# A change to a kernel

A Trainium2 kernel in raw Bass for eight cores. Each change is traced through the code before it is run; then its result is given, and at the end why.

## The reference

~~~python
import math
import jax, jax.numpy as jnp
from jax import lax
import numpy as np
D_MODEL = 1024
BATCH = 8
SEQ = 2048
DEPTH = 4
DEC_BATCH = 128
DEC_SEQ = 8
PAST_LEN = 16384
PAGE_SIZE = 128
N_MIXERS = 2
POOL_WINDOWS = (2, 4, 8, 16)
POOL_GROUPS = len(POOL_WINDOWS)
POOL_GW = D_MODEL // POOL_GROUPS
POOL_MAXW = max(POOL_WINDOWS)
POOL_BUF = POOL_MAXW - 1
GLA_HEADS = 4
GLA_DK = D_MODEL // 2
GLA_DV = D_MODEL
GLA_DKH = GLA_DK // GLA_HEADS
GLA_DVH = GLA_DV // GLA_HEADS
GLA_GATE_RANK = 16
GLA_GATE_TEMP = 16.0
GLA_CHUNK = 32
GLA_IN = 2 * GLA_DK + 2 * GLA_DV + GLA_GATE_RANK
D_FF = ((8 * D_MODEL + 3 * 256 - 1) // (3 * 256)) * 256
N_POOL_LAYERS = (DEPTH + 1) // 2
N_GLA_LAYERS = DEPTH // 2
EPS = 1e-6
kernel_name = "pool_gla_hybrid_decoder_step"
def rmsnorm(x, g):
    xf = x.astype(jnp.float32)
    y = xf * lax.rsqrt(jnp.mean(xf * xf, axis=-1, keepdims=True) + EPS)
    return y.astype(x.dtype) * g
def swiglu(h, w1, w3, w2):
    return (jax.nn.silu(h @ w1) * (h @ w3)) @ w2
def pool_mixer(u, ctx, pos, w_pool, scale):
    B, T, D = u.shape
    ext = jnp.concatenate([jnp.zeros((B, 1, D), u.dtype), ctx.astype(u.dtype), u], axis=1)
    cs = jnp.cumsum(ext.astype(jnp.float32), axis=1)
    lag = jnp.concatenate(
        [cs[:, POOL_MAXW - w:POOL_MAXW - w + T, g * POOL_GW:(g + 1) * POOL_GW]
         for g, w in enumerate(POOL_WINDOWS)], axis=-1)
    sums = (cs[:, POOL_MAXW:] - lag).reshape(B, T, POOL_GROUPS, POOL_GW)
    wins = jnp.array(POOL_WINDOWS, dtype=jnp.int32)
    counts = jnp.minimum(pos[:, None] + 1, wins[None, :]).astype(jnp.float32)
    pooled = sums / counts[None, :, :, None]
    diff = (pooled - u.astype(jnp.float32).reshape(B, T, POOL_GROUPS, POOL_GW)).astype(u.dtype)
    y = jnp.einsum('btgc,gcd->btgd', diff, w_pool).reshape(B, T, D) * scale
    new_ctx = ext[:, -POOL_BUF:]
    return y, new_ctx
def gla_recurrence(q, k, v, log_a, S0):
    B, T, H, _ = q.shape
    C = min(GLA_CHUNK, T)
    n = -(-T // C)
    pad = n * C - T
    def prep(t):
        t = jnp.pad(t.astype(jnp.float32), ((0, 0), (0, pad), (0, 0), (0, 0)))
        return t.reshape(B, n, C, H, t.shape[-1]).transpose(1, 0, 3, 2, 4)
    qs, ks, vs, gs = prep(q), prep(k), prep(v), prep(log_a)
    mask = jnp.tril(jnp.ones((C, C), dtype=bool))[:, :, None]
    def step(S, inp):
        qc, kc, vc, gc = inp
        b = jnp.cumsum(gc, axis=2)
        diff = b[:, :, :, None, :] - b[:, :, None, :, :]
        decay = jnp.exp(jnp.where(mask, diff, -jnp.inf))
        A = jnp.einsum('bhid,bhjd,bhijd->bhij', qc, kc, decay)
        o = jnp.einsum('bhij,bhjv->bhiv', A, vc) + jnp.einsum('bhid,bhdv->bhiv', qc * jnp.exp(b), S)
        b_last = b[:, :, -1:, :]
        S_new = jnp.exp(b_last[:, :, 0, :, None]) * S + jnp.einsum('bhjd,bhjv->bhdv', kc * jnp.exp(b_last - b), vc)
        return S_new, o
    S_fin, os_ = lax.scan(step, S0.astype(jnp.float32), (qs, ks, vs, gs))
    o = os_.transpose(1, 0, 3, 2, 4).reshape(B, n * C, H, -1)[:, :T]
    return o, S_fin
def gla_mixer(u, S0, w_in, w_a2, b_a, norm_w, w_o):
    B, T, _ = u.shape
    proj = u @ w_in
    q = proj[..., :GLA_DK].reshape(B, T, GLA_HEADS, GLA_DKH) * (GLA_DKH ** -0.5)
    k = proj[..., GLA_DK:2 * GLA_DK].reshape(B, T, GLA_HEADS, GLA_DKH)
    v = proj[..., 2 * GLA_DK:2 * GLA_DK + GLA_DV].reshape(B, T, GLA_HEADS, GLA_DVH)
    r = proj[..., 2 * GLA_DK + GLA_DV:2 * GLA_DK + 2 * GLA_DV]
    a_low = proj[..., 2 * GLA_DK + 2 * GLA_DV:]
    log_a = (jax.nn.log_sigmoid((a_low @ w_a2 + b_a).astype(jnp.float32)) / GLA_GATE_TEMP)
    log_a = log_a.reshape(B, T, GLA_HEADS, GLA_DKH)
    o, S = gla_recurrence(q, k, v, log_a, S0)
    o = o * lax.rsqrt(jnp.mean(o * o, axis=-1, keepdims=True) + EPS)
    o = o.astype(u.dtype) * norm_w.reshape(GLA_HEADS, GLA_DVH)
    o = o.reshape(B, T, GLA_DV) * jax.nn.silu(r)
    return o @ w_o, S.astype(S0.dtype)
def trunk(x, pool_ctx, gla_S, pos, norm_mix, norm_ffn, norm_final, pool_w, pool_scale,
          gla_w_in, gla_w_a2, gla_b_a, gla_norm, gla_w_o, ffn_w1, ffn_w3, ffn_w2):
    new_pool, new_gla = [], []
    for i in range(DEPTH):
        h = rmsnorm(x, norm_mix[i])
        j = i // N_MIXERS
        if i % N_MIXERS == 0:
            y, c = pool_mixer(h, pool_ctx[j], pos, pool_w[j], pool_scale[j])
            new_pool.append(c)
        else:
            y, S = gla_mixer(h, gla_S[j], gla_w_in[j], gla_w_a2[j], gla_b_a[j], gla_norm[j], gla_w_o[j])
            new_gla.append(S)
        x = x + y
        x = x + swiglu(rmsnorm(x, norm_ffn[i]), ffn_w1[i], ffn_w3[i], ffn_w2[i])
    return rmsnorm(x, norm_final), jnp.stack(new_pool), jnp.stack(new_gla)
def setup_inputs(seed: int = 0) -> dict:
    key = jax.random.key(seed)
    ks = jax.random.split(key, 20)
    f32 = jnp.float32
    nrm = lambda k, shape, s: jax.random.normal(k, shape, f32) * s
    return {
        "x_prompt": nrm(ks[0], (BATCH, SEQ, D_MODEL), 1.0),
        "x_sample": nrm(ks[1], (DEC_BATCH, DEC_SEQ, D_MODEL), 1.0),
        "state_pool": nrm(ks[2], (N_POOL_LAYERS, DEC_BATCH, POOL_BUF, D_MODEL), 1.0),
        "state_gla": nrm(ks[3], (N_GLA_LAYERS, DEC_BATCH, GLA_HEADS, GLA_DKH, GLA_DVH), 0.3),
        "norm_mix": 1.0 + nrm(ks[4], (DEPTH, D_MODEL), 0.02),
        "norm_ffn": 1.0 + nrm(ks[5], (DEPTH, D_MODEL), 0.02),
        "norm_final": 1.0 + nrm(ks[6], (D_MODEL,), 0.02),
        "pool_w": nrm(ks[7], (N_POOL_LAYERS, POOL_GROUPS, POOL_GW, POOL_GW), POOL_GW ** -0.5),
        "pool_scale": 1.0 + nrm(ks[8], (N_POOL_LAYERS, D_MODEL), 0.1),
        "gla_w_in": nrm(ks[9], (N_GLA_LAYERS, D_MODEL, GLA_IN), D_MODEL ** -0.5),
        "gla_w_a2": nrm(ks[10], (N_GLA_LAYERS, GLA_GATE_RANK, GLA_DK), GLA_GATE_RANK ** -0.5),
        "gla_b_a": nrm(ks[11], (N_GLA_LAYERS, GLA_DK), 0.1),
        "gla_norm": 1.0 + nrm(ks[12], (N_GLA_LAYERS, GLA_DV), 0.02),
        "gla_w_o": nrm(ks[13], (N_GLA_LAYERS, GLA_DV, D_MODEL), GLA_DV ** -0.5),
        "ffn_w1": nrm(ks[14], (DEPTH, D_MODEL, D_FF), D_MODEL ** -0.5),
        "ffn_w3": nrm(ks[15], (DEPTH, D_MODEL, D_FF), D_MODEL ** -0.5),
        "ffn_w2": nrm(ks[16], (DEPTH, D_FF, D_MODEL), D_FF ** -0.5),
    }
def reference(x_prompt, x_sample, state_pool, state_gla, norm_mix, norm_ffn, norm_final, pool_w, pool_scale,
              gla_w_in, gla_w_a2, gla_b_a, gla_norm, gla_w_o, ffn_w1, ffn_w3, ffn_w2):
    B, T = x_prompt.shape[0], x_prompt.shape[1]
    Bs, Ts = x_sample.shape[0], x_sample.shape[1]
    pos_prompt = jnp.arange(T, dtype=jnp.int32)
    pos_sample = PAST_LEN + jnp.arange(Ts, dtype=jnp.int32)
    pool0 = jnp.zeros((N_POOL_LAYERS, B, POOL_BUF, D_MODEL), x_prompt.dtype)
    gla0 = jnp.zeros((N_GLA_LAYERS, B, GLA_HEADS, GLA_DKH, GLA_DVH), jnp.float32)
    y_prompt, new_pool_prompt, new_gla_prompt = trunk(
        x_prompt, pool0, gla0, pos_prompt, norm_mix, norm_ffn, norm_final, pool_w, pool_scale,
        gla_w_in, gla_w_a2, gla_b_a, gla_norm, gla_w_o, ffn_w1, ffn_w3, ffn_w2)
    y_sample, new_pool_sample, new_gla_sample = trunk(
        x_sample, state_pool, state_gla, pos_sample, norm_mix, norm_ffn, norm_final, pool_w, pool_scale,
        gla_w_in, gla_w_a2, gla_b_a, gla_norm, gla_w_o, ffn_w1, ffn_w3, ffn_w2)
    return (y_prompt, y_sample, new_pool_prompt, new_gla_prompt, new_pool_sample, new_gla_sample)
~~~

## The kernel

This version passes the check below. Parts that the changes do not touch are left out, as marked.

~~~python
import contextlib
import collections
import numpy as np
import concourse.bass as bass
import concourse.mybir as mybir
from concourse.bass_utils import run_bass_kernel_spmd
F32 = mybir.dt.float32
BF16 = mybir.dt.bfloat16
AF = mybir.ActivationFunctionType
ALU = mybir.AluOpType
D = 1024
NC8 = 8
NCH = 8
# ... lines 14 to 16 left out
NT = SEQ + NSS * TS
# ... lines 18 to 21 left out
STS = [(0, 512), (512, 512), (1024, 512), (1536, 512), (2048, 128)]
SAMPLE = 4
# ... lines 24 to 27 left out
V_MIX = 0
# ... lines 29 to 33 left out
C_ID = 0
# ... lines 35 to 37 left out
C_IC = 400
NCONST = 460
# ... lines 40 to 42 left out
class Prog:
# ... lines 44 to 51 left out
        self.at = {e: 0.0 for e in self.ENGS}
# ... lines 53 to 57 left out
    def regions(ap):
# ... lines 59 to 77 left out
        if inner_s != 1 or nouter > 64:
            hi = f0 + sum((c - 1) * abs(s) for s, c in free) + 1
# ... lines 80 to 86 left out
        return ap.tensor.name.startswith("ps")
# ... lines 88 to 95 left out
        for lo, hi in ranges:
# ... lines 97 to 113 left out
    def add(self, eng, fn, reads=(), writes=(), is_dma=False, extra=(), took=0.3):
# ... lines 115 to 203 left out
    def finalize(self, nc, stack):
# ... lines 205 to 242 left out
        for ins in allins:
# ... lines 244 to 259 left out
            for k, (sem, val, d) in need_d.items():
# ... lines 261 to 263 left out
                ins.waits.append((sem, val))
# ... lines 265 to 268 left out
            for d in sorted(need_e.values(), key=lambda x: -x.uid):
                if known[d.eng] >= d.semval:
                    continue
                ins.waits.append((self.esem[d.eng], d.semval))
# ... lines 273 to 301 left out
class Step:
    __slots__ = ("fn", "need", "give", "urgent", "lane", "seq", "cells")
    def __init__(self, fn, need=(), give=(), urgent=False, lane=0):
        self.fn = fn
        self.urgent = urgent
        self.need = tuple(need)
        self.give = tuple(give)
        self.lane = lane
        self.seq = None
        self.cells = None
# ... lines 312 to 322 left out
class Ring:
# ... lines 324 to 334 left out
    def pump(self, most=None):
# ... lines 336 to 338 left out
        while most != 0 and self.free and self.todo:
            s = self.free.popleft()
            key, load = self.todo.popleft()
            self.held[key] = (s, load(s))
            most = most - 1 if most is not None else None
    def view(self, key):
        if self.still and key not in self.held:
            load = [f for k, f in self.todo if k == key][0]
# ... lines 347 to 351 left out
    def done(self, key):
        if self.still:
            return
        s, _ = self.held.pop(key)
# ... lines 356 to 360 left out
        for _ in range(k):
# ... lines 362 to 371 left out
def merge(P, banks, rings, counts, main, groups, slack, behind):
# ... lines 373 to 408 left out
    while True:
# ... lines 410 to 423 left out
        if heads:
# ... lines 425 to 429 left out
            if pick is None:
# ... lines 431 to 435 left out
                if cand:
                    t, _, s = min(cand)
# ... lines 438 to 446 left out
def build_program():
# ... lines 448 to 474 left out
    with stack:
        def sb(name, shape, dt):
            return stack.enter_context(nc.sbuf_tensor(name, list(shape), dt))
        xT = sb("xT", [128, NCH, NT], F32)
        hT = sb("hT", [128, NCH, NT], BF16)
# ... lines 480 to 485 left out
        cst = sb("cst", [128, NCONST], F32)
        smk = sb("smk", [128, NSCAN], BF16)
        idb = sb("idb", [128, 128], BF16)
# ... lines 489 to 498 left out
        class Area:
            def __init__(self, at):
                self.at = at
            def take(self, nbytes):
                r = self.at
                self.at += (nbytes + 127) // 128 * 128
                assert self.at <= ARENA_BYTES, self.at
                return r
            def f(self, n):
                o = self.take(4 * n)
                return arena[:, o // 4: o // 4 + n]
            def b(self, n):
                o = self.take(2 * n)
                return arena_b[:, o // 2: o // 2 + n]
# ... lines 513 to 519 left out
        def mm(out, lhsT, rhs, start=True, stop=True):
            k = many(rhs) * (4 if rhs.dtype == F32 else 1)
            return P.add("pe", lambda e: e.matmul(out, lhsT, rhs, start=start, stop=stop),
                         reads=[lhsT, rhs], writes=[out], took=max(k, 128) / 2400.0 + 0.003)
# ... lines 524 to 539 left out
        def tt(eng, out, in0, in1, op):
            return P.add(eng, lambda e: e.tensor_tensor(out, in0, in1, op), reads=[in0, in1], writes=[out],
                         took=dve_us(many(out)))
# ... lines 543 to 546 left out
        def stt(out, in0, scalar, in1, op0, op1):
            reads = [in0, in1] + ([] if isinstance(scalar, (int, float)) else [scalar])
            return P.add("dve", lambda e: e.scalar_tensor_tensor(out, in0, scalar, in1, op0, op1),
                         reads=reads, writes=[out], took=dve_us(many(out)) + 0.03)
        def scan(out, data0, data1, initial, op0, op1):
            reads = [data0, data1] + ([] if isinstance(initial, (int, float)) else [initial])
            return P.add("dve", lambda e: e.tensor_tensor_scan(out, data0, data1, initial, op0, op1),
                         reads=reads, writes=[out], took=dve_us(2 * many(out)))
        def cp(eng, out, in_):
            if eng == "act":
                return act(out, in_, AF.Copy)
            return P.add(eng, lambda e: e.tensor_copy(out, in_), reads=[in_], writes=[out], took=dve_us(many(out)))
        def memset(eng, out, val):
            return P.add(eng, lambda e: e.memset(out, val), writes=[out], took=dve_us(many(out)))
# ... lines 561 to 566 left out
        def vcol(base, idx):
            return vecs[:, base + idx: base + idx + 1]
# ... lines 569 to 572 left out
        ident = cst[:, C_ID:C_ID + 128]
# ... lines 574 to 586 left out
        def plan_ffn(p, l):
# ... lines 588 to 591 left out
            def rows(c0, g, m):
                def load(s):
                    v = s[:, 0:g * 256].rearrange("p (k n) -> p k n", k=g)
                    dma("pool", v, w2[l][c0 * 128:(c0 + g) * 128, m * 128:(m + 2) * 128]
                        .rearrange("(k p) n -> p k n", p=128))
                    return v
                return load
            def wide(c0, i):
                def load(s):
                    v = s.rearrange("p (k n) -> p k n", k=2)
                    dma("pool", v, w2[l][(c0 + 2 * i) * 128:(c0 + 2 * i + 2) * 128, :]
                        .rearrange("(k p) n -> p k n", p=128))
                    return v
# ... lines 605 to 615 left out
        def plan_gla(p, j):
            wi = w_in[j].rearrange("(k p) n -> p k n", p=128)
            def qk(h):
                def load(s):
                    v = s.rearrange("p (a k n) -> p a k n", a=2, k=8)
                    for a in range(2):
                        dma("pool", v[:, a], wi[:, :, a * 512 + h * 128:a * 512 + (h + 1) * 128])
                    return v
                return load
            def vr(h, base):
                def load(s):
                    v = s.rearrange("p (k n) -> p k n", k=8)
                    dma("pool", v, wi[:, :, base + h * 256:base + (h + 1) * 256])
                    return v
                return load
            def wo(h):
                def load(s):
                    v = s.rearrange("p (k n) -> p k n", k=2)
                    dma("pool", v, w_o[j][h * 256:(h + 1) * 256, :].rearrange("(k p) n -> p k n", p=128))
                    return v
                return load
# ... lines 637 to 641 left out
        def plan_pool(j):
            def load(s):
                v = s.rearrange("p (g k n) -> p g k n", g=4, k=2)
                dma("pool", v, pool_w[j].rearrange("g (k p) n -> p g k n", p=128))
                return v
            gring.plan(("pw", j), load)
        rsn = Count()
        counts = [rsn]
        def norm_stat_steps(t, got, need=(), lane=0):
            t0, n = STS[t]
            def sq(c):
                act(hT[:, c:c + 2, t0:t0 + n], xT[:, c:c + 2, t0:t0 + n], AF.Square, scale=1.0 / 32.0)
            def ones(cs):
                for c in cs:
                    mm(got["b"][:, 0:n], onesb[:, :], hT[:, c, t0:t0 + n], start=(c == 0), stop=(c == NCH - 1))
            def s2():
                got["b"] = banks.get()
                ones(range(0, 4))
            def s3():
                ones(range(4, 8))
                rs = rstd[rsn.next() % 2 if lane == 0 else lane % 2]
                act(rs[:, 0:n], got["b"][:, 0:n], AF.Ln, bias=EPS)
                act(rs[:, 0:n], rs[:, 0:n], AF.Exp, scale=-0.5)
                banks.put(got["b"])
                got["rs"] = rs
            return [Step(lambda c=c: sq(c), [("xm",) + k[1:] + (c + 1,) for k in need], lane=lane) for c in (0, 2, 4, 6)] + [
                Step(s2, lane=lane), Step(s3, lane=lane)]
        def weave(body, tail):
            at = len(body) - 4
            out = body[:at + 2]
            for i in range(2):
                out += [tail[i], body[at + 2 + i]]
            return out + tail[2:]
        def norm_steps(t, gbase, need=(), give=(), lane=0):
            t0, n = STS[t]
            got = {"rs": rstd[0]}
            def apply(cs):
                for c in cs:
                    stt(hT[:, c, t0:t0 + n], xT[:, c, t0:t0 + n], vcol(gbase, c), got["rs"][:, 0:n],
                        ALU.mult, ALU.mult)
            return norm_stat_steps(t, got, need, lane) + [
                Step(lambda: apply(range(0, 4)), urgent=True, lane=lane),
                Step(lambda: apply(range(4, 8)), give=give, urgent=True, lane=lane)]
        def ffn_steps(p, l, half, tanh):
            tiles = HALVES[half]
            steps = []
            nth = Count()
            counts.append(nth)
            def ab(bi, c0, pr, jj, t, last):
                t0, n = STS[t]
                j = 2 * pr + jj
                cs = slice(jj * 128, (jj + 1) * 128)
                st = {}
                def s1():
                    W1 = fring.view((p, bi, "w1", pr))
                    a = st["a"] = banks.get()
                    for k in range(NCH):
                        mm(a[:, 0:n], W1[:, k, cs], hT[:, k, t0:t0 + n], start=(k == 0), stop=(k == NCH - 1))
                    th = st["th"] = fth[nth.next() % 2]
                    if tanh:
                        act(th[:, 0:n], a[:, 0:n], AF.Tanh, scale=0.5)
                    else:
                        act(th[:, 0:n], a[:, 0:n], AF.Silu)
                        banks.put(a)
                    if last:
                        fring.done((p, bi, "w1", pr))
                def s2():
                    W3 = fring.view((p, bi, "w3", pr))
                    b = banks.get()
                    th = st["th"]
                    if tanh:
                        stt(th[:, 0:n], th[:, 0:n], 1.0, st["a"][:, 0:n], ALU.add, ALU.mult)
                        banks.put(st["a"])
                    for k in range(NCH):
                        mm(b[:, 0:n], W3[:, k, cs], hT[:, k, t0:t0 + n], start=(k == 0), stop=(k == NCH - 1))
                    tt("dve", gb[:, j, HCOL[t]:HCOL[t] + n], th[:, 0:n], b[:, 0:n], ALU.mult)
                    banks.put(b)
                    if last:
                        fring.done((p, bi, "w3", pr))
                need = [("fn", l, t)] if bi == 0 and j == 0 else []
                return [Step(s1, need), Step(s2)]
            def yy(bi, g, m, t, last, give):
                t0, n = STS[t]
                wide = p == 8 and bi == 3
                def s():
                    py = banks.get()
                    ms = slice((m % 2) * 128, (m % 2 + 1) * 128)
                    for j in range(g):
# ... lines 730 to 733 left out
                        mm(py[:, 0:n], wt, gb[:, j, HCOL[t]:HCOL[t] + n], start=(j == 0), stop=(j == g - 1))
                    x = xT[:, m, t0:t0 + n]
                    if tanh:
                        stt(x, py[:, 0:n], 0.5, x, ALU.mult, ALU.add)
                    else:
                        tt("dve", x, py[:, 0:n], x, ALU.add)
                    banks.put(py)
                    if last and wide:
                        if m == NCH - 1:
# ... lines 743 to 746 left out
                return Step(s, give=give)
            blocks = blocks_of(p)
            for bi, (c0, g) in enumerate(blocks):
                final = bi == len(blocks) - 1
                abs_ = {(pr, t): [x for jj in range(2) for x in ab(bi, c0, pr, jj, t, t == tiles[-1] and jj == 1)]
                        for pr in range(g // 2) for t in tiles}
                ys = {(m, t): yy(bi, g, m, t, t == tiles[-1] and (m % 2 == 1),
                                 ([("xm", l, t, m)] + [("x", l, t)] * (m == NCH - 1)) if final else ())
                      for m in range(NCH) for t in tiles}
                if p == 8 and final:
                    for t in tiles:
                        for pr in range(g // 2):
                            steps += abs_[pr, t]
                        steps += [ys[m, t] for m in range(NCH)]
                    continue
                if p == 1 and bi == 0:
                    for t in (0, 1):
                        for pr in range(g // 2):
                            steps += abs_[pr, t]
                        steps += [ys[m, t] for m in range(NCH)]
                    for pr in range(g // 2):
                        steps += abs_[pr, SAMPLE]
                    steps += [ys[m, SAMPLE] for m in range(NCH)]
                    continue
                if bi == 0:
                    order = [(pr, t) for t in tiles for pr in range(g // 2)]
                else:
                    order = [(pr, t) for pr in range(g // 2) for t in tiles]
                for o_ in order:
                    steps += abs_[o_]
                if final:
                    steps += [ys[m, t] for t in tiles for m in range(NCH)]
                else:
# ... lines 780 to 839 stand in the diff
            def grp(g):
                def s():
                    PW = gring.view(("pw", j))
                    for m in range(2):
                        pb = banks.get()
                        for k in range(2):
                            mm(pb[:, 0:n], PW[:, g, k, m * 128:(m + 1) * 128], hT[:, 2 * g + k, t0:t0 + n],
                               start=(k == 0), stop=(k == 1))
                        c = 2 * g + m
                        stt(xT[:, c, t0:t0 + n], pb[:, 0:n], vcol(V_PSC + j * 8, c), xT[:, c, t0:t0 + n],
                            ALU.mult, ALU.add)
                        banks.put(pb)
                return s
            return [Step(grp(g)) for g in range(4)]
        ebn = Count()
        counts.append(ebn)
        def pool_prompt_steps(l, si, need=()):
            j = l // 2
            t0, n = STS[si]
            got = {}
            def chunk(c):
                def s():
# ... lines 862 to 892 stand in the diff
            si = SAMPLE
            t0, n = STS[si]
            got = {}
            ES = ESF[:, 16:384].rearrange("p (b n) -> p b n", b=16)
            SW3 = SWN[:, :].rearrange("p (b n) -> p b n", b=16)
            def s0():
                for part, (r0, nr) in enumerate([(0, 128), (128, 112)]):
                    dma("sp", STG[part][0:nr, :], sp_in[j].rearrange("b r d -> (b r) d")[r0:r0 + nr, :])
                dma("sp", nps[j][:, 0:7, :], sp_in[j][:, 8:15, :])
                memset("dve", ESF[:, 0:16], 0.0)
            def ctx(c):
                def s():
                    pc = banks.get()
                    for part, (r0, nr) in enumerate([(0, 128), (128, 112)]):
                        mm(pc[:, r0:r0 + nr], STG[part][0:nr, c * 128:(c + 1) * 128], ident[0:nr, 0:nr])
                    cp("act", ES[:, :, 0:15], pc[:, 0:240].rearrange("p (b r) -> p b r", b=16))
                    banks.put(pc)
                return s
            def chunk(c):
# ... lines 912 to 919 stand in the diff
                        return
                    scan(SWN[:, :], ESF[:, 16:384], ESF[:, 16 - w:384 - w], 0.0, ALU.add, ALU.subtract)
                    stt(hT[:, c, t0:t0 + n].rearrange("p (b t) -> p b t", b=16), SW3[:, :, 15:23], 1.0 / w,
                        ES[:, :, 15:23], ALU.mult, ALU.subtract)
                return s
            def turn(c):
                def s():
                    if c % 4 == 0:
                        got["u"] = banks.get()
                    mm(got["u"][:, (c % 4) * 128:(c % 4 + 1) * 128], USc[:, :], ident)
                    if c % 4 == 3:
                        got["u%d" % (c // 4)] = got["u"]
                return s
            def outs():
                for half in range(2):
                    cp("act", STG[0][:, half * 512:(half + 1) * 512], got["u%d" % half][:, :])
                    banks.put(got["u%d" % half])
                for b in range(NSS):
                    dma("sp", nps[j][b, 7:15, :], STG[0][b * 8:(b + 1) * 8, :])
            steps = [Step(s0, urgent=True)] + norm_stat_steps(si, got, need)
            for c in range(NCH):
                steps += [Step(ctx(c)), Step(chunk(c), urgent=True), Step(turn(c))]
            return steps + pool_mm_steps(j, si) + [Step(outs)]
        def pool_out(j):
            def outp():
# ... lines 945 to 951 stand in the diff
                gring.done(("pw", j))
            return Step(outp)
        def pool_steps(l, half):
            steps = []
            for t in HALVES[half]:
                need = [("x", l - 1, t)] if l > 0 else []
                ns = norm_steps(t, V_FFN + l * 8, give=[("fn", l, t)])
                if t == SAMPLE:
                    steps += pool_sample_steps(l, need) + ns
                else:
                    steps += weave(pool_prompt_steps(l, t, need), ns)
            if half == 1:
                steps.append(pool_out(l // 2))
            return steps
        GA = Area(0)
        Ust = GA.f(1024).rearrange("p (h n) -> p h n", h=4)
        ec = GA.f(64).rearrange("p (h t n) -> p h t n", h=4, t=4)
        ecs = GA.f(16)
        e1 = GA.f(512)
        Ep = GA.f(512)
        qtb = [GA.b(512) for _ in range(2)]
        kt = GA.b(512)
        khtok = GA.b(512).rearrange("p (t n) -> p t n", t=4)
        At = GA.b(512).rearrange("p (t n) -> p t n", t=4)
        vt = GA.b(1024).rearrange("p (t n) -> p t n", t=4)
        sr = GA.b(1024).rearrange("p (c n) -> p c n", c=2)
        og = GA.b(1024).rearrange("p (c n) -> p c n", c=2)
        rs2 = GA.f(512)
        tmpf_o = [GA.take(2048) for _ in range(2)]
        tmpf = [arena[:, o // 4:o // 4 + 512] for o in tmpf_o]
        Sbf = GA.b(1280).rearrange("p (t n) -> p t n", t=5)
        S0f = [GA.f(512).rearrange("p (b n) -> p b n", b=2) for _ in range(3)]
        S0b = [GA.b(512).rearrange("p (b n) -> p b n", b=2) for _ in range(4)]
# ... lines 985 to 987 left out
        def gla_steps(p, l, half):
            j = l // 2
            tiles = HALVES[half]
# ... lines 991 to 996 left out
            if half == 0:
                steps.append(Step(gate_w, urgent=True, lane=2))
            def alow(t):
                t0, n = STS[t]
                def s():
                    pb = banks.get()
                    for k in range(NCH):
                        mm(pb[0:16, 0:n], WAL[:, k, :], hT[:, k, t0:t0 + n], start=(k == 0), stop=(k == NCH - 1))
                    cp("act", AL[0:16, HCOL[t]:HCOL[t] + n], pb[0:16, 0:n])
                    banks.put(pb)
                return Step(s, lane=2)
            for t in tiles:
                steps += norm_steps(t, V_MIX + l * 8, need=[("x", l - 1, t)], lane=2) + [alow(t)]
            units = [(h, t) for h in range(4) for t in tiles]
            def unit(i):
                h, t = units[i]
                t0, n = STS[t]
                nt = n // 128
                smp = t == SAMPLE
                tg0 = t0 // 128
                first, lastu = t in (0, 2), t == tiles[-1]
                qt = qtb[i % 2]
                mask = cst[:, C_MASK_S:C_MASK_S + 128] if smp else cst[:, C_MASK_P:C_MASK_P + 128]
# ... lines 1020 to 1026 left out
                def g1a():
                    X = B["X"] = banks.get()
                    mm(X[:, 0:n], WA[0:17, h * 128:(h + 1) * 128], AL[0:17, HCOL[t]:HCOL[t] + n])
# ... lines 1030 to 1033 left out
                def g2():
                    scan(e1[:, 0:n], sm, e1[:, 0:n], 0.0, ALU.mult, ALU.add)
                    act(Ep[:, 0:n], e1[:, 0:n], AF.Exp, scale=-1.0 / 16.0)
                    act(e1[:, 0:n], e1[:, 0:n], AF.Exp, scale=1.0 / 16.0)
                    if smp:
                        cp("dve", ecs[:, :], Ep[:, 7:128:8])
                    else:
                        cp("dve", ec[:, h, t, :], Ep[:, 127:512:128])
                def q():
                    b = banks.get()
                    for k in range(NCH):
                        mm(b[:, 0:n], W("qk")[:, 0, k, :], hT[:, k, t0:t0 + n], start=(k == 0), stop=(k == NCH - 1))
                    stt(qt[:, 0:n], b[:, 0:n], scale_q, Ep[:, 0:n], ALU.mult, ALU.mult)
                    banks.put(b)
                def k_():
                    b = banks.get()
                    for k in range(NCH):
                        mm(b[:, 0:n], W("qk")[:, 1, k, :], hT[:, k, t0:t0 + n], start=(k == 0), stop=(k == NCH - 1))
                    tt("dve", kt[:, 0:n], b[:, 0:n], e1[:, 0:n], ALU.mult)
                    banks.put(b)
                    drop("qk")
                def r(c):
                    def s():
                        b = banks.get()
                        for k in range(NCH):
                            mm(b[:, 0:n], W("r")[:, k, c * 128:(c + 1) * 128], hT[:, k, t0:t0 + n],
                               start=(k == 0), stop=(k == NCH - 1))
                        act(tmpf[c][:, 0:n], b[:, 0:n], AF.Tanh, scale=0.5)
                        stt(sr[:, c, 0:n], tmpf[c][:, 0:n], 1.0, b[:, 0:n], ALU.add, ALU.mult)
# ... lines 1063 to 1066 left out
                def v(half_):
                    def s():
                        ts_ = [x for x in (2 * half_, 2 * half_ + 1) if x < nt]
                        if ts_:
                            b = banks.get()
                            for i_, x in enumerate(ts_):
                                for k in range(NCH):
                                    mm(b[:, i_ * 256:(i_ + 1) * 256], hT[:, k, t0 + x * 128:t0 + (x + 1) * 128],
                                       W("v")[:, k, :], start=(k == 0), stop=(k == NCH - 1))
                            nn = len(ts_)
                            cp("act", vt[:, ts_[0]:ts_[0] + nn, :], b[:, 0:nn * 256].rearrange("p (t n) -> p t n", t=nn))
# ... lines 1078 to 1081 left out
                def a():
                    b = banks.get()
                    for x in range(nt):
                        sl = slice(x * 128, (x + 1) * 128)
                        mm(b[:, sl], kt[:, sl], qt[:, sl])
                    tt("dve", At[:, 0:nt, :], b[:, 0:n].rearrange("p (t n) -> p t n", t=nt),
                       mask.unsqueeze(1).broadcast_to([128, nt, 128]), ALU.mult)
                    banks.put(b)
                def tr():
                    b = banks.get()
                    for x in range(nt):
                        sl = slice(x * 128, (x + 1) * 128)
                        mm(b[:, sl], kt[:, sl], idb[:, :])
                    if smp:
                        cp("act", khs[:, :], b[:, 0:n])
                    else:
                        cp("act", khtok[:, 0:nt, :], b[:, 0:n].rearrange("p (t n) -> p t n", t=nt))
# ... lines 1099 to 1158 left out
                    def f():
                        for e in es:
                            for i_ in range(2):
                                b_ = 2 * e + i_
                                for c in range(2):
                                    mm(B["O"][c][:, b_ * 8:b_ * 8 + 8], S0b[e % 4][:, i_, c * 128:(c + 1) * 128],
                                       qt[:, b_ * 8:b_ * 8 + 8], start=False, stop=(b_ == NSS - 1))
                            if e < 4:
                                s0b_load(e + 4)
                        if es[-1] == 7:
                            osq()
                    return f
                def eighth(e):
                    def f():
                        Sf = S0f[e % 3]
                        q_ = e // 2
                        Db = banks.get()
                        mm(Db[:, :], khs[32 * q_:32 * q_ + 32, :], vm[32 * q_:32 * q_ + 32, (e % 2) * 2:(e % 2) * 2 + 2, :])
                        tt("dve", Sf, Sf, Db[:, :].rearrange("p (b n) -> p b n", b=2), ALU.add)
                        banks.put(Db)
                        for i_ in range(2):
                            b_ = 2 * e + i_
                            act(Sf[:, i_, :], Sf[:, i_, :], AF.Copy, scale=ecs[:, b_:b_ + 1])
                        dma("sp", ngs[j][2 * e:2 * e + 2, h].rearrange("b d v -> d b v"), Sf)
                        if e + 3 < 8:
                            s0f_load(e + 3)
# ... lines 1185 to 1199 left out
                def w(ms):
                    def s():
                        for m in ms:
                            py = banks.get()
                            for c in range(2):
                                mm(py[:, 0:n], W("o")[:, c, m * 128:(m + 1) * 128], og[:, c, 0:n],
                                   start=(c == 0), stop=(c == 1))
                            tt("dve", xT[:, m, t0:t0 + n], py[:, 0:n], xT[:, m, t0:t0 + n], ALU.add)
# ... lines 1208 to 1216 left out
            def st(*fns, urgent=False, lane=0):
# ... lines 1218 to 1221 left out
                if fs:
                    steps.append(Step(run, urgent=urgent, lane=lane))
            PR, BA, SS = 4, 3, 5
            st(U[0]["g1a"], U[0]["g1b"], lane=PR)
            st(U[0]["g2"], urgent=True, lane=PR)
            for i in range(len(U) + 1):
# ... lines 1228 to 1232 left out
                st(Bu.get("s"), urgent=True, lane=PR)
                if A and A["smp"]:
                    st(A["s0"], urgent=True, lane=BA)
# ... lines 1236 to 1248 left out
                st(Bu.get("g"), urgent=True, lane=BA)
# ... lines 1250 to 1258 left out
                if Bu and Bu["h"] == 3:
                    ns = norm_steps(Bu["t"], V_FFN + l * 8, give=[("fn", l, Bu["t"])], lane=BA)
                    steps.append(ns[0])
# ... lines 1262 to 1266 left out
                st(N.get("g2"), urgent=True, lane=PR)
# ... lines 1268 to 1271 left out
        FA = Area(0)
        ystg = [FA.f(1024) for _ in range(6)]
        dg = FA.f(1024).rearrange("p (c n) -> p c n", c=8)
        rst = [FA.f(32) for _ in range(2)]
        def final_steps(half):
            steps = []
            def gains():
                for c in range(NCH):
                    ts1("dve", dg[:, c, :], ident, vcol(V_FIN, c), ALU.mult)
            if half == 0:
                steps.append(Step(gains))
            def tile(t):
                t0, n = STS[t]
                nt = n // 128
                rs = rst[t % 2]
                got = {}
                def sq(c):
                    act(hT[:, c:c + 2, t0:t0 + n], xT[:, c:c + 2, t0:t0 + n], AF.Square, scale=1.0 / 32.0)
                def stat():
                    b = banks.get()
                    for x in range(nt):
                        for c in range(NCH):
                            mm(b[:, x * 8:x * 8 + 8], hT[:, c, t0 + x * 128:t0 + (x + 1) * 128], onesb[:, 0:8],
                               start=(c == 0), stop=(c == NCH - 1))
                    act(rs[:, 0:nt * 8], b[:, 0:nt * 8], AF.Ln, bias=EPS)
                    act(rs[:, 0:nt * 8], rs[:, 0:nt * 8], AF.Exp, scale=-0.5)
                    banks.put(b)
                def turn(i):
                    x, hf = i // 2, i % 2
                    def s():
                        pb = got[i] = banks.get()
                        for cc in range(4):
                            c = hf * 4 + cc
                            mm(pb[:, cc * 128:(cc + 1) * 128], xT[:, c, t0 + x * 128:t0 + (x + 1) * 128], dg[:, c, :])
                    return s
                def out(i):
                    x, hf = i // 2, i % 2
                    tg = t0 // 128 + x
                    def s():
                        st = ystg[tg % 6]
                        o_ = st[:, hf * 512:(hf + 1) * 512]
                        if hf == 0:
                            act(o_, got[i][:, :], AF.Copy, scale=rs[:, x * 8:x * 8 + 1])
                        else:
                            ts1("dve", o_, got[i][:, :], rs[:, x * 8:x * 8 + 1], ALU.mult)
                            dma("sp", y_out[tg * 128:(tg + 1) * 128, :], st)
                        banks.put(got[i])
                    return s
                early = 6 if t == 3 else 0
                for c in (0, 2, 4, 6):
                    steps.append(Step(lambda c=c: sq(c), [("xm", 3, t, c + 1)]))
                steps.extend(Step(turn(i)) for i in range(early))
                steps.append(Step(stat))
                for i in range(2 * nt):
                    if i >= early:
                        steps.append(Step(turn(i)))
                    steps.append(Step(out(i)))
                    if i == early - 1:
                        steps.extend(Step(turn(k)) for k in range(early, 2 * nt))
                        early = 2 * nt
            for t in HALVES[half]:
                tile(t)
            return steps
        plan_pool(0)
        plan_gla(2, 0)
        plan_gla(3, 0)
        plan_pool(1)
        plan_gla(6, 1)
        plan_gla(7, 1)
        for p in range(1, 9):
            plan_ffn(p, (p - 1) // 2)
        gring.pump(1)
        gring.lend(fring, 4)
        def pump_all():
            if not fring.still:
                fring.pump()
                gring.pump()
        main = [[] for _ in range(10)]
        side = [[] for _ in range(10)]
        for p in range(1, 9):
            main[p] = ffn_steps(p, (p - 1) // 2, (p - 1) % 2, p in (2, 3, 6, 7))
        for p in range(0, 8):
            l, half = p // 2, p % 2
# ... lines 1355 to 1361 stand in the diff
                for c in range(NCH):
                    side[p] += p0[6 + c:7 + c] + more[c * per:(c + 1) * per]
                side[p] += [Step(pump_all, urgent=True)] + p0[14:] + p1[6:]
                side[p] += input_steps(SAMPLE) + p2[:1] + p2[1:]
                continue
            side[p] += pool_steps(l, half) if l % 2 == 0 else gla_steps(p, l, half)
        side[8] = final_steps(0)
        side[9] = final_steps(1)
        flat = [x for m in main for x in m]
        groups = [side[0] + side[1], side[2] + side[3], side[4] + side[5], side[6] + side[7], side[8] + side[9]]
        merge(P, banks, [fring, gring], counts, flat, groups, 0.15, BEHIND)
        P.finalize(nc, stack)
        with nc.Block() as block:
            @block.tensor
            def _(e):
                P.emit("pe", e)
            @block.scalar
            def _(e):
                P.emit("act", e)
            @block.vector
            def _(e):
                P.emit("dve", e)
            @block.gpsimd
            def _(e):
                P.emit("pool", e)
            @block.sync
            def _(e):
                P.emit("sp", e, final=True)
    return nc, P
def _make_consts():
# ... lines 1392 to 1400 left out
    for g in range(4):
        w = 2 << g
        t = np.arange(15)
        c[:, C_IC + g * 15:C_IC + (g + 1) * 15] = (1.0 / np.minimum(t + 1, w)).astype(np.float32)[None, :]
# ... lines 1405 to 1410 left out
def _colvec(v):
    v = np.asarray(v, np.float32).reshape(-1, NCH, 128)
    return np.ascontiguousarray(v.transpose(2, 0, 1).reshape(128, -1))
_CACHE = {}
def kernel(x_prompt, x_sample, state_pool, state_gla, norm_mix, norm_ffn, norm_final, pool_w, pool_scale,
# ... lines 1416 to 1420 left out
    nc, _ = _CACHE["nc"]
# ... lines 1422 to 1430 left out
    for c in range(NC8):
# ... lines 1432 to 1436 left out
        in_maps.append(m)
# ... lines 1438 to 1447 left out
~~~

## The check

Each version is built for the chip and then run in the instruction-level simulator with its race detector on. The run must end, and the outputs must be finite and agree with the reference within bounds. A version can fail by a data race, a semaphore race, a deadlock, NaN or inf, wrong values, a read of memory that it has not written, or a refusal by the build. The simulator fills memory that was never written with NaN and refuses most reads of bytes that still belong to an earlier tile. The race detector takes semaphore waits and drains, with what follows from them, as order. Queue order serves between TensorE's matmuls and transposes, except in the row-tile case below; on another engine it does not order a compute instruction's write after an earlier compute instruction's read, whatever the distance. It also counts as data races, when nothing orders them, two engines on one PSUM bank and 32-partition quadrant, reads included; two matmuls from different row tiles of one tiling mode into one bank and quadrant; and two Pool instructions in which different Q7 cores both read or both write the same 16 partitions, the cores being counted from each operand's start partition. A wait on an engine's compute instruction covers its earlier compute instructions. Most reads of SBUF or PSUM bytes last written under another tensor's name are refused, padding included.

## Change 1, to the kernel above

~~~diff
--- before.py
+++ after.py
@@ -780,60 +780,38 @@
                     steps += [ys[m, t] for m in range(NCH) for t in tiles]
             return steps
         PA = Area(0)
-        EB = [PA.f(528) for _ in range(4)]
-        WB = [PA.f(512) for _ in range(2)]
-        HAL = PA.f(128).rearrange("p (c n) -> p c n", c=8)
-        WL = PA.f(8)
+        EC = PA.f(8 * 544).rearrange("p (c n) -> p c n", c=8)
+        WB = [PA.f(528) for _ in range(2)]
         T15 = PA.f(15)
         STG = [PA.f(1024) for _ in range(2)]
         ESF = PA.f(384)
         SWN = PA.f(368)
         USc = PA.f(128)
-        IA = Area(PA.at)
-        iobuf = STG
-        ihi = [IA.b(1024) for _ in range(2)]
-        ilo = [IA.b(1024) for _ in range(2)]
         IF = Area(PA.at)
-        iobuf4 = STG + [IF.f(1024) for _ in range(2)]
+        iobuf = STG + [IF.f(1024)]
         def input_steps(si):
             t0, n = STS[si]
             steps = []
-            plain = True
             def one(t):
-                io, hi, lo = iobuf[t % 2], ihi[t % 2], ilo[t % 2]
-                if plain:
-                    io = iobuf4[t % 4]
-                def s1():
+                io = iobuf[t % 3]
+                def load():
                     dma("sp", io, xin[t * 128:(t + 1) * 128, :])
-                def conv():
-                    cp("act", hi[:, :], io[:, :])
-                    tt("dve", lo[:, :], io[:, :], hi[:, :], ALU.subtract)
-                def s2():
+                def turn():
                     for half in range(2):
                         pb = banks.get()
                         for cc in range(4):
                             c = half * 4 + cc
-                            if plain:
-                                mm(pb[:, cc * 128:(cc + 1) * 128], io[:, c * 128:(c + 1) * 128], ident)
-                                continue
-                            mm(pb[:, cc * 128:(cc + 1) * 128], hi[:, c * 128:(c + 1) * 128], idb[:, :],
-                               start=True, stop=False)
-                            mm(pb[:, cc * 128:(cc + 1) * 128], lo[:, c * 128:(c + 1) * 128], idb[:, :],
-                               start=False, stop=True)
-                        cp("act" if half == 0 or plain else "dve", xT[:, half * 4:half * 4 + 4, t * 128:(t + 1) * 128],
+                            mm(pb[:, cc * 128:(cc + 1) * 128], io[:, c * 128:(c + 1) * 128], ident)
+                        cp("act", xT[:, half * 4:half * 4 + 4, t * 128:(t + 1) * 128],
                            pb[:, :].rearrange("p (c n) -> p c n", c=4))
                         banks.put(pb)
-                return s1, s2, conv
+                return Step(load, urgent=True), Step(turn)
             pairs = [one(t) for t in range(t0 // 128, (t0 + n) // 128)]
-            ahead = 3 if plain else 2
-            for pr in pairs[:ahead]:
-                steps.append(Step(pr[0], urgent=True))
-            for i, (_, s2, conv) in enumerate(pairs):
-                if not plain:
-                    steps.append(Step(conv))
-                if i + ahead < len(pairs):
-                    steps.append(Step(pairs[i + ahead][0], urgent=True))
-                steps.append(Step(s2))
+            steps += [p[0] for p in pairs[:2]]
+            for i, (_, turn) in enumerate(pairs):
+                if i + 2 < len(pairs):
+                    steps.append(pairs[i + 2][0])
+                steps.append(turn)
             return steps
         def pool_mm_steps(j, t):
             t0, n = STS[t]
@@ -862,31 +840,28 @@
                     w = 2 << (c // 2)
                     rs = got["rs"]
                     en = ebn.next()
-                    Eb = EB[en % 4]
+                    Eb = EC[:, c, :]
                     Wb = WB[en % 2]
-                    if si == 0:
-                        memset("pool", Eb[:, 0:16], 0.0)
-                    else:
-                        cp("pool", Eb[:, 0:16], HAL[:, c, :])
-                    stt(Eb[:, 16:16 + n], xT[:, c, t0:t0 + n], vcol(V_MIX + l * 8, c), rs[:, 0:n],
+                    lo = 33 - w
+                    stt(Eb[:, 32:32 + n], xT[:, c, t0:t0 + n], vcol(V_MIX + l * 8, c), rs[:, 0:n],
                         ALU.mult, ALU.mult)
-                    cp("pool", HAL[:, c, :], Eb[:, n:n + 16])
                     if w == 2:
                         if si == 0:
-                            cp("dve", Eb[:, 15:16], Eb[:, 16:17])
-                        tt("dve", hT[:, c, t0:t0 + n], Eb[:, 15:15 + n], Eb[:, 16:16 + n], ALU.subtract)
-                        return
-                    scan(Wb[:, 0:n], Eb[:, 16:16 + n], Eb[:, 16 - w:16 - w + n],
-                         0.0 if si == 0 else WL[:, c:c + 1], ALU.add, ALU.subtract)
+                            cp("dve", Eb[:, 31:32], Eb[:, 32:33])
+                        tt("dve", hT[:, c, t0:t0 + n], Eb[:, 31:31 + n], Eb[:, 32:32 + n], ALU.subtract)
+                    else:
+                        scan(Wb[:, 0:n + w - 1], Eb[:, lo:32 + n], Eb[:, lo - w:32 + n - w], 0.0, ALU.add, ALU.subtract)
+                        stt(hT[:, c, t0:t0 + n], Wb[:, w - 1:w - 1 + n], 1.0 / w, Eb[:, 32:32 + n], ALU.mult, ALU.subtract)
+                    if si == 0 and w > 2:
+                        g = c // 2
+                        tt("dve", T15[:, :], Wb[:, w - 1:w + 14], cst[:, C_IC + g * 15:C_IC + (g + 1) * 15], ALU.mult)
+                        tt("dve", hT[:, c, 0:15], T15[:, :], Eb[:, 32:47], ALU.subtract)
                     if si < 3:
-                        cp("pool", WL[:, c:c + 1], Wb[:, n - 1:n])
-                    stt(hT[:, c, t0:t0 + n], Wb[:, 0:n], 1.0 / w, Eb[:, 16:16 + n], ALU.mult, ALU.subtract)
-                    if si == 0:
-                        g = c // 2
-                        tt("dve", T15[:, :], Wb[:, 0:15], cst[:, C_IC + g * 15:C_IC + (g + 1) * 15], ALU.mult)
-                        tt("dve", hT[:, c, 0:15], T15[:, :], Eb[:, 16:31], ALU.subtract)
+                        cp("pool", Eb[:, 33 - w:32], Eb[:, n + 33 - w:n + 32])
                 return s
-            return (norm_stat_steps(si, got, need) + [Step(chunk(c), urgent=True) for c in range(NCH)]
+            def clean():
+                memset("dve", EC[:, :, 0:32], 0.0)
+            return ([Step(clean)] * (si == 0) + norm_stat_steps(si, got, need) + [Step(chunk(c), urgent=True) for c in range(NCH)]
                     + pool_mm_steps(j, si))
         def pool_sample_steps(l, need=()):
             j = l // 2
@@ -912,8 +887,9 @@
                 def s():
                     w = 2 << (c // 2)
                     rs = got["rs"]
-                    stt(USc[:, :], xT[:, c, t0:t0 + n], vcol(V_MIX + l * 8, c), rs[:, 0:n], ALU.mult, ALU.mult)
-                    cp("pool", ES[:, :, 15:23], USc[:, :].rearrange("p (b t) -> p b t", b=16))
+                    stt(ES[:, :, 15:23], xT[:, c, t0:t0 + n].rearrange("p (b t) -> p b t", b=16), vcol(V_MIX + l * 8, c),
+                        rs[:, 0:n].rearrange("p (b t) -> p b t", b=16), ALU.mult, ALU.mult)
+                    cp("act", USc[:, :].rearrange("p (b t) -> p b t", b=16), ES[:, :, 15:23])
                     if w == 2:
                         tt("dve", hT[:, c, t0:t0 + n].rearrange("p (b t) -> p b t", b=16), ES[:, :, 14:22],
                            ES[:, :, 15:23], ALU.subtract)
@@ -945,7 +921,7 @@
                 for half in range(2):
                     pb = banks.get()
                     for cc in range(4):
-                        mm(pb[0:15, cc * 128:(cc + 1) * 128], HAL[:, half * 4 + cc, 1:16], ident)
+                        mm(pb[0:15, cc * 128:(cc + 1) * 128], EC[:, half * 4 + cc, 529:544], ident)
                     cp("act", STG[1][0:15, half * 512:(half + 1) * 512], pb[0:15, :])
                     banks.put(pb)
                 dma("sp", npp[j], STG[1][0:15, :])
@@ -1355,7 +1331,8 @@
             if p == 0:
                 ps = pool_steps(0, 0)
                 each = 6 + NCH + 4 + 8
-                p0, p1, p2 = ps[:each], ps[each:2 * each], ps[2 * each:]
+                p0, p1, p2 = ps[1:each + 1], ps[each + 1:2 * each + 1], ps[2 * each + 1:]
+                side[p].append(ps[0])
                 side[p] += input_steps(0) + p0[:6] + input_steps(1) + p1[:6]
                 more = [s for si in (2, 3) for s in input_steps(si)]
                 per = (len(more) + 7) // 8
~~~

### Trace

1. The diff, hunk by hunk.
 - Arena layout: `EB`, `HAL` and `WL` go. `EC` (8 rows of 544 f32) arrives, and `WB` grows to 528. The never-taken `ihi`/`ilo` path goes.
 - Input: three `iobuf` slots instead of four, with loads two ahead.
 - Prompt `chunk`: data at `Eb[:, 32:544]`, halo below 32, scan from 0.0, halo copied inside `Eb` on Pool. A new `clean` step zeroes `EC[:, :, 0:32]`.
 - Sample `chunk`: `stt` writes `ES` directly, and ACT copies it to `USc`.
 - `pool_out`: reads `EC[:, c, 529:544]`.
 - Pass 0: `ps[0]` is placed first and the slices shift by one.

2. Space. `take` pads to 128 bytes. `EC` 17408, `WB` 2×2176 = 4352, `T15` 128, `STG` 8192, `ESF` 1536, `SWN` 1536, `USc` 512 give 33664. `IF.f(1024)` makes 37760. `ARENA_BYTES` is not printed, but the untouched `GA` bounds it.
 - `Ust` 4096, `ec` 256, `ecs` 128, `e1`+`Ep` 4096: 8576.
 - `qtb` 2048, `kt`+`khtok`+`At` 3072: 13696.
 - `vt`+`sr`+`og` 6144, `rs2` 2048, `tmpf` 4096: 25984.
 - `Sbf` 2560, `S0f` 6144, `S0b` 4096: 38784.
 The passing kernel satisfies the assert at 38784, so 37760 fits.

3. Input slots. For `input_steps(0)`, t = 0..3 use slots 0, 1, 2, 0. The order is load 0, load 1, load 2, turn 0, load 3, turn 1, turn 2, turn 3. Could load 3 overwrite slot 0 early? Turn 0 is recorded first, and `add` gets the matmul's read and the DMA's write as operands of the same arena bytes. In general load t+2 reuses the slot of t-1, already turned. `input_steps(1)` starts with t = 4, 5 in slots 1, 2, whose last users 1 and 2 are turned. SAMPLE is t = 16, slot 1 = `STG[1]`; its turn is listed before `p2`'s `s0` loads `STG`. The order holds.

4. Scan arithmetic, w = 16, n = 512. `lo` = 17. data0 = `Eb[:, 17:544]`, 527 long; data1 = `Eb[:, 1:528]`, 527 long; `Wb[:, 0:527]` fits 528. Starting at 0.0, the state at column i is sum(17..i) - sum(1..i-16). That equals the window sum only if columns 1..16 sum to zero. Are they zero for later tiles? `cp("pool", Eb[:, 33 - w:32], ...)` writes columns 17..31 only, 15 elements, so 1..16 keep `clean`'s zeros. The first output, `Wb[:, 15]`, is column 32: sum(17..32).
 - w = 4: `lo` = 29, data1 from 25; columns 25..28 must be zero and the halo is 29..31. Consistent.
 - w = 8: `lo` = 25, data1 from 17; columns 17..24 are zero, halo 25..31. Consistent.

5. Halo source. For w = 16 it is `Eb[:, 529:544]`, the last 15 tokens. For w = 2 it is column 543 into 31. Tile 3 has `si < 3` false, so nothing is copied. Source and destination are disjoint. The w = 2 branch no longer returns early, and the copy now supplies column 31 for tiles 1, 2 and 3. For tile 0, column 31 is set to column 32, giving difference 0 as the reference needs. The old branch had the same unscaled E[i-1] - E[i].

6. First 15 tokens. `Wb[:, w - 1:w + 14]` is 15 long from column 32; `Eb[:, 32:47]` is the matching input. `C_IC + g * 15` holds 1/min(t+1, w). The general `stt` writes `hT` first and the correction overwrites it later, both through tracked DVE operations, as before.

7. Order around the Pool copy. It reads 529..543, which the next tile's DVE `stt` overwrites, and writes 17..31, which the current scan read. Both are cross-engine hazards that queue order does not settle. All operands go through `add` as reads and writes, and `finalize` appends waits such as `ins.waits.append((self.esem[d.eng], d.semval))`. The dependency body is left out, but the new slices are plain unit-step ranges of the same tensor. Consecutive Pool copies start at partition 0 with all 128 partitions, so each Q7 core keeps its own 16, and the Trainium skill's hazard over partitions of a different core is not present.

8. Initialisation. Column 1 onwards is read by tile 0's scan; `clean` wrote 0..31 in all eight rows. In pass 0, tile 0's body is 1+6+8+4 = 19 steps, and with `ns` of 8 it makes 27. `ps[0]` is `clean`, `p0 = ps[1:27]`, `p1 = ps[27:53]`, and `p2` the rest. `p0[6+c]` for c = 0..7 are the chunks and `p0[14:]` starts at the woven matmuls. `more` has 16 steps, so `per` = 2 covers all. `weave` counts from the end, so the extra head step does not move its cut.

9. Second pool layer. `clean` in side[4] has no `need`. Could it run while side[3] still uses the GLA arena, so that GLA refills the zeros? The body of `merge` is left out. `groups` lists `side[2] + side[3]` and `side[4] + side[5]` separately; GLA's `Ust` and the pool buffers both start at arena byte 0, and GLA state must survive across its tiles, so separate groups suggest sequential arena users. The printed lines show no overlap, but they do not prove the barrier. This stays the least certain place.

10. Sample path. `ES` is 16 blocks of 23. `stt` out is [128,16,8], with `xT` and `rs` split 128 = 16×8, matching. All three are SBUF operands starting at partition 0, legal on DVE. `s0` zeroed `ESF[:, 0:16]`, `ctx` wrote columns 0..14 of each block and `stt` writes 15..22, so ACT's copy and the scan read initialised bytes. `USc` is then written by ACT and read by `turn`'s matmul, tracked. The previous chunk's `turn` read of `USc` precedes the new write in the list.

11. Context output. With tile 3's data at 32..543, `529:544` is the last 15 tokens in order. `pool_out` follows tiles 2 and 3 in half 1. The sample steps use `ESF`, `SWN` and `STG`, disjoint from `EC`. The lhsT is [128,15] and the output `pb[0:15, ...]`, a consistent shape. Each c has its own row, so nothing has overwritten it.

12. Weighing. Space, slot rotation, scan algebra, halo, slices and sample shapes all close. The riskiest new access is the scan's read of columns 33-2w..32-w; it is closed by `memset("dve", EC[:, :, 0:32], 0.0)` together with a halo write limited to `33 - w:32`. What remains is the unprinted group boundary before the second `clean`. The forecast is a pass.

Verdict before the run: it passes the check (chance of passing: 87 in 100).

### Result

The version passed the check. It also gave the right result on a Trainium2 chip.

## Why change 1 passed

A near version gave wrong values:

~~~text
output 0 (8, 2048, 1024): relative error 1.706e-01 (under 2e-2 is asked for); farthest at (5, 932, 414): -2.4453141689300537 for -1.1578947305679321
output 1 (128, 8, 1024): relative error 6.337e-03 (under 2e-2 is asked for); farthest at (124, 1, 551): -0.10285692662000656 for -0.054701849818229675
output 2 (2, 8, 15, 1024): relative error 1.037e-01 (under 2e-2 is asked for); farthest at (1, 2, 2, 371): -0.6430529356002808 for 0.10358764231204987
output 3 (2, 8, 4, 128, 256): relative error 1.971e-01 (under 2e-2 is asked for); farthest at (1, 6, 3, 50, 173): -14.422616958618164 for -9.17952823638916
[cut]
~~~

From that version to this one:

~~~diff
--- before.py
+++ after.py
@@ -858,5 +858,5 @@
                         tt("dve", hT[:, c, 0:15], T15[:, :], Eb[:, 32:47], ALU.subtract)
                     if si < 3:
-                        cp("pool", Eb[:, 32 - w:32], Eb[:, n + 32 - w:n + 32])
+                        cp("pool", Eb[:, 33 - w:32], Eb[:, n + 33 - w:n + 32])
                 return s
             def clean():
~~~

The scan is the fragile place. With `initial` 0.0 and data0 starting at column `lo = 33 - w`, its state at column i is the w-wide window sum minus whatever stands in columns 33-2w to 32-w. These columns are subtracted but never added, so they must be zero. `memset("dve", EC[:, :, 0:32], 0.0)` makes them zero. `cp("pool", Eb[:, 33 - w:32], ...)` restores only the w-1 halo columns and leaves them alone.

The near version copied w columns, from `32 - w`. For w = 16, column 16 then held the input 16 tokens before the tile. data1, `Eb[:, 1:528]`, subtracted it while data0 began at 17. Each sum of that chunk in tiles 1 to 3 was short by that one constant. For w = 2 no scan runs, and the extra column 30 is unread.

The message fits. The sample output, built in `ESF`, stays at 6.337e-03, while prompt outputs 0, 2 and 3 fail. The farthest point of output 0, token 932, lies in tile 1, and that of output 2 lies in layer index 1, downstream of wrong activations. The deciding rule comes from the code's scan arithmetic.

The trace in hindsight. The forecast was right. Step 4 decided it: it found that columns 1..16 must sum to zero and that the copy writes "columns 17..31 only, 15 elements", which is exactly the line where the near version differs. The arena totals 33664, 37760 and 38784, the 527-long scan, the 27 steps of tile 0 and the 16 steps of `more` all recount.

Step 9 rested on the left-out body of `merge`, and step 7 on the left-out dependency body. The passing check settles both doubts for this program: the second `clean` did not lose its zeros, and no race was reported around the Pool copy.

To carry over. When a carried scan state is replaced by a recomputed halo, write out the first output column and check that every column which the lagged operand subtracts was either added by the leading operand or is still zero after the halo copy, on the second tile as well as the first.
